# A change to a kernel

A Trainium2 kernel in Tile for eight cores. Each change is traced through the code before it is run; then its result is given, and at the end why.

## The inputs

From the reference program:

~~~python
D_MODEL = 2048
BATCH = 1
SEQ = 512
DEPTH = 2
N_META = 16
BLOCK = 128
PAD_FRONT = BLOCK - N_META
REAL_START = BLOCK
RMS_EPS = 1e-6
NEG_INF = -1e30
LOG_FLOOR = 1e-30
HA = 4
DK_A = 128
DV_A = 128
A_WIDTH = HA * DV_A
CHUNK_A = 16
HB = 16
KVH_B = 2
DH_B = 64
B_WIDTH = HB * DH_B
WINDOW = 128
ROPE_THETA = 10000.0
POOL_WINDOWS = (2, 4, 8, 16)
NG_C = 4
CG_C = 128
C_WIDTH = NG_C * CG_C
MIX_WIDTH = A_WIDTH + B_WIDTH + C_WIDTH
IN_SIZES = (HA * DK_A, HA * DK_A, A_WIDTH, A_WIDTH,
            B_WIDTH, KVH_B * DH_B, KVH_B * DH_B, B_WIDTH,
            C_WIDTH, C_WIDTH)
IN_COLS = sum(IN_SIZES)
kernel_name = "hymba_hgrn2_swa_pool_hybrid"
_drawn_inputs = setup_float32
def setup_float32(seed: int = 0) -> dict:
    key = jax.random.key(0)
    ks = jax.random.split(key, 12)
    f32 = jnp.float32
    return {
        "x": jax.random.normal(ks[0], (BATCH, SEQ, D_MODEL), f32),
        "meta_tokens": jax.random.normal(ks[1], (N_META, D_MODEL), f32),
        "lb_logits": 0.5 * jax.random.normal(ks[2], (DEPTH, HA * DK_A), f32),
        "norm_g": 1.0 + 0.02 * jax.random.normal(ks[3], (DEPTH, D_MODEL), f32),
        "w_in": jax.random.normal(ks[4], (DEPTH, D_MODEL, IN_COLS), f32) * D_MODEL ** -0.5,
        "q_norm_g": 1.0 + 0.02 * jax.random.normal(ks[5], (DEPTH, DH_B), f32),
        "k_norm_g": 1.0 + 0.02 * jax.random.normal(ks[6], (DEPTH, DH_B), f32),
        "attn_sinks": 0.5 * jax.random.normal(ks[7], (DEPTH, HB), f32),
        "hgrn_norm_g": 1.0 + 0.02 * jax.random.normal(ks[8], (DEPTH, DV_A), f32),
        "pool_w": jax.random.normal(ks[9], (DEPTH, NG_C, CG_C, CG_C), f32) * CG_C ** -0.5,
        "pool_scale": 1.0 + 0.02 * jax.random.normal(ks[10], (DEPTH, C_WIDTH), f32),
        "w_out": jax.random.normal(ks[11], (DEPTH, MIX_WIDTH, D_MODEL), f32) * MIX_WIDTH ** -0.5,
    }
def setup_float32(seed=0):
    import zlib
    import numpy as np
    out = dict(_drawn_inputs(seed))
    spreads = {}
    factors = {'lb_logits': 3.598,
     'norm_g': 3.665,
     'q_norm_g': 8.0,
     'k_norm_g': 8.0,
     'attn_sinks': 8.0,
     'hgrn_norm_g': 7.446,
     'pool_scale': 8.0}
    for name, (base, spread) in spreads.items():
        noise = np.random.default_rng([zlib.crc32(name.encode()), seed]).standard_normal(out[name].shape)
        drawn = base * np.exp(spread * noise) if base else spread * noise
        out[name] = __import__('jax').numpy.asarray(drawn.astype(out[name].dtype))
    for name, factor in factors.items():
        out[name] = (out[name] * factor).astype(out[name].dtype)
    return out
def setup_inputs():
    return {k: jnp.asarray(v).astype(jnp.bfloat16) for k, v in setup_float32(0).items()}
~~~

## The kernel

This version passes the check below. Parts that the changes do not touch are left out, as marked.

~~~python
import ml_dtypes
import numpy as np
import concourse.bass as bass
from concourse import mybir
BF = mybir.dt.bfloat16
F32 = mybir.dt.float32
ACT = mybir.ActivationFunctionType
OP = mybir.AluOpType
D = 2048
NM = 16
NT = 528
TS = [272, 256]
T0 = [0, 272]
EPS = 1e-6
FLOOR = 1e-30
NEG = -1e30
WINDOWS = (2, 4, 8, 16)
def input_shard_spec():
    return {"w_out": (None, None, ("core_a", "core_b", "hbm"))}
def _constants():
    bf = ml_dtypes.bfloat16
    c = {}
    c["ident"] = np.eye(128, dtype=np.float32).astype(bf)
    j = np.arange(128)[:, None]
    i = np.arange(128)[None, :]
# ... lines 26 to 62 left out
def kernel(tc, ins, outs):
    nc = tc.nc
    V, S, PE, G = nc.vector, nc.scalar, nc.tensor, nc.gpsimd
# ... lines 66 to 68 left out
    S.preload_act_table_set("natural_log_exp_and_others")
    pool_cm = tc.sbuf_pool(name="per", bufs=1)
    P = pool_cm.__enter__()
    inl_cache = {}
    def inl(name):
        if name not in inl_cache:
            inl_cache[name] = nc.inline_tensor(np.ascontiguousarray(cst[name]), name="c_" + name)
        return inl_cache[name]
    def ptile(shape, dt, name):
        return P.tile(shape, dt, name=name)
    rmix = [[ptile([128, 16, TS[h]], BF, f"rmix{h}") for h in range(2)]] * 2
    xT = [ptile([128, 16, TS[h]], BF, f"xT{h}") for h in range(2)]
    hT1 = xT
    win = [[ptile([128, 16, 128], BF, f"win{l}_{j}") for j in range(6)] for l in range(2)]
    def flat(t):
        return t[:].rearrange("p a b -> p (a b)")
    rss = [ptile([8, TS[h]], F32, f"rss{h}") for h in range(2)]
    gat = [flat(win[0][b]).rearrange("p (r f) -> p r f", r=8) for b in range(4)]
    shared = [t[:] for t in rmix[0]] + [t[:] for t in hT1] + [t[:] for t in rss] + gat
    xm = flat(win[1][4])[0:16]
    xb = [flat(win[1][b]) for b in range(2)]
    ident = ptile([128, 128], BF, "ident")
    nc.scalar.dma_start(out=ident[:], in_=inl("ident")[:])
    rowg = ptile([32, 128], BF, "rowg")
    nc.scalar.dma_start(out=rowg[:], in_=ins["norm_g"].rearrange("l (k p) -> (l k) p", p=128))
    nc.sync.dma_start(out=xm, in_=ins["meta_tokens"][:, :])
    for b in range(2):
        nc.sync.dma_start(out=xb[b], in_=ins["x"][0, b * 128:(b + 1) * 128, :])
    ones_f = ptile([128, 128], F32, "ones_f")
    V.memset(ones_f[:], 1.0)
    ones_b = ptile([128, 128], BF, "ones_b")
    V.memset(ones_b[:], 1.0)
    epsb = ptile([128, 1], F32, "epsb")
    V.memset(epsb[:], EPS)
    wout = [ptile([128, 16, 256], BF, f"wout{l}") for l in range(2)]
    rows = ptile([6, 128], BF, "rows")
    cosT = ptile([128, NT], F32, "cosT")
    sinT = ptile([128, NT], F32, "sinT")
    rotb = ptile([128, 128], BF, "rotb")
    bones = ptile([128, 128], BF, "bones")
    amask = ptile([128, 272], BF, "amask")
    xo = ptile([128, 4, 256], BF, "xo")
    xom = ptile([16, 256], BF, "xom")
    h0 = [ptile([128, 2, TS[h]], BF, f"h0{h}") for h in range(2)]
    h1b = [ptile([128, 2, TS[h]], BF, f"h1b{h}") for h in range(2)]
    def arm(role, cc):
        isA = role == "A"
        r = pid % 4
        nh = 1 if isA else 3
        w_r = [ins["w_in"][l].rearrange("(k p) c -> p k c", p=128) for l in range(2)]
        kv2 = (r // 2) * 64
        if isA:
            cols = [[(512 + r * 128, 128)], [(r * 128, 128)], [(1024 + r * 128, 128)],
                    [(2048 + r * 256, 64), (3072 + kv2, 64)], [(3328 + r * 256, 64), (3200 + kv2, 64)],
# ... lines 123 to 127 left out
        def load_w(l, j):
            o = 0
            for c, n in cols[j]:
                nc.sync.dma_start(out=win[l][j][:, :, o:o + n], in_=w_r[l][:, :, bass.ds(c, n)])
                o += n
        with tc.sbuf_pool(name="arm" + role, bufs=1) as A1, \
                tc.sbuf_pool(name="wk" + role, bufs=2) as W2, \
                tc.psum_pool(name="pj" + role, bufs=2) as PJ, \
                tc.psum_pool(name="pb" + role, bufs=2) as PB:
            sq_ = nc.scalar
            if isA:
                sq_.dma_start(out=rows[0:2, :], in_=ins["lb_logits"][:, bass.ds(r * 128, 128)])
                sq_.dma_start(out=rows[2:4, :], in_=ins["hgrn_norm_g"][:, :])
# ... lines 141 to 149 left out
            gsr = A1.tile([2, 128], BF, name="gsr")
            sinkb = A1.tile([128, 2, nh], BF, name="sinkb")
            h_lo = r * 4 if isA else r * 4 + 1
            sq_.dma_start(out=gsr[:], in_=ins["norm_g"][1:2, bass.ds(co, 256)].rearrange("a (c p) -> (a c) p", p=128))
            ld = nc.sync.dma_start
# ... lines 155 to 168 left out
            if isA:
                lvl = A1.tile([128, 8, 128], BF, name="lvl")
                ld(out=lvl[:], in_=inl("lvl").rearrange("p (n i) -> p n i", n=8))
            else:
                band = A1.tile([128, 400], BF, name="band")
                pw = A1.tile([128, 2, 128], BF, name="pw")
# ... lines 175 to 183 left out
            psg = PB.tile([128, 32], BF, name="psg", tag="mi")
            PE.transpose(psg[:], rowg[:], ident[0:32, 0:32])
            gam = A1.tile([128, 32], F32, name="gam")
            V.tensor_copy(gam[:], psg[:])
            prm = A1.tile([128, 6], F32, name="prm")
            def params():
                psr = PB.tile([128, 6], BF, name="psr", tag="mi")
                PE.transpose(psr[:], rows[:], ident[0:6, 0:6])
                V.tensor_copy(prm[:], psr[:])
            def gcol(l, k):
                return gam[:, l * 16 + k:l * 16 + k + 1]
            nsink = A1.tile([128, 2, nh], F32, name="nsink")
            psink = A1.tile([128, 2, nh], F32, name="psink")
            lb = A1.tile([128, 8], F32, name="lb") if isA else None
            gqs = [4] if isA else [0, 2]
            rotg = [[A1.tile([128, 128], BF, name=f"rotg{l}{t}") for t in range(len(gqs))] for l in range(2)]
            gsel = A1.tile([128, 2], F32, name="gsel")
            def setup2():
                params()
                for l in range(2):
                    for t, c in enumerate(gqs):
                        V.tensor_scalar(out=rotg[l][t][:], in0=rotb[:], scalar1=prm[:, c + l:c + l + 1], scalar2=None, op0=OP.mult)
                V.tensor_scalar(out=nsink[:], in0=sinkb[:], scalar1=-1.0, scalar2=None, op0=OP.mult)
                V.tensor_copy(psink[:], sinkb[:])
                if isA:
                    V.tensor_tensor(out=lb[:, 0:1], in0=prm[:, 0:1], in1=prm[:, 1:2], op=OP.max)
                    V.tensor_scalar(out=lb[:, 1:3], in0=prm[:, 0:2], scalar1=lb[:, 0:1], scalar2=None, op0=OP.subtract)
                    S.activation(out=lb[:, 1:3], in_=lb[:, 1:3], func=ACT.Exp)
                    V.tensor_tensor(out=lb[:, 0:1], in0=lb[:, 1:2], in1=lb[:, 2:3], op=OP.add)
                    V.reciprocal(out=lb[:, 0:1], in_=lb[:, 0:1])
                    V.tensor_tensor(out=lb[:, 3:4], in0=lb[:, 2:3], in1=lb[:, 0:1], op=OP.mult)
                    V.tensor_scalar(out=lb[:, 4:5], in0=lb[:, 3:4], scalar1=-1.0, scalar2=1.0, op0=OP.mult, op1=OP.add)
                    V.tensor_scalar(out=lb[:, 5:6], in0=lb[:, 3:4], scalar1=-1.0, scalar2=None, op0=OP.add)
                    V.tensor_scalar(out=lb[:, 6:7], in0=lb[:, 3:4], scalar1=-1.0, scalar2=FLOOR, op0=OP.mult, op1=OP.add)
                pg = PB.tile([128, 2], BF, name="pg", tag="mi")
                PE.transpose(pg[:], gsr[:], ident[0:2, 0:2])
                V.tensor_copy(gsel[:], pg[:])
            hasLo = True
            hasHi = not isA
            kz, vz = [], []
            for l in range(2):
                kz.append([None, None])
                vz.append([None, None])
                for s in range(2):
                    if (s == 1 and not hasHi):
                        continue
                    kt = A1.tile([128, NT], BF, name=f"kz{l}{s}")
                    vt = A1.tile([128, 5, 128], BF, name=f"vz{l}{s}")
                    G.memset(kt[64 * (1 - s):64 * (1 - s) + 64, :], 0.0)
                    G.memset(vt[:], 0.0)
                    kz[l][s] = kt
                    vz[l][s] = vt
            NPB = 4
            pbuf = [A1.tile([128, 384], BF, name=f"pbuf{i}") for i in range(NPB)]
# ... lines 238 to 240 left out
            rs = [[A1.tile([128, TS[h]], F32, name=f"rs{l}{h}") for h in range(2)] for l in range(2)]
            def xprep(h):
                blocks = [(xm, 16, 0), (xb[0], 128, 16), (xb[1], 128, 144)] if h == 0 else [(xb2[0], 128, 0), (xb2[1], 128, 128)]
                T = TS[h]
                for k in range(16):
                    tag = ("mi", "po", "big")[k % 3]
                    pt = PB.tile([128, T], BF, name="pxt", tag=tag)
                    for t, n, o in blocks:
                        PE.transpose(pt[:, o:o + n], t[:, k * 128:(k + 1) * 128], ident[0:n, 0:n])
                    if k % 3 != 2:
                        V.tensor_scalar(out=xT[h][:, k, :], in0=pt[:], scalar1=gcol(0, k), scalar2=None, op0=OP.mult)
                    else:
                        S.activation(out=xT[h][:, k, :], in_=pt[:], func=ACT.Copy, scale=gcol(0, k))
                    yield 0.3
            def xss(h):
                blocks = [(xm, 16, 0), (xb[0], 128, 16), (xb[1], 128, 144)] if h == 0 else [(xb2[0], 128, 0), (xb2[1], 128, 128)]
                T = TS[h]
                dgs = []
                for t, n, o in blocks:
                    ss = W2.tile([128, 1], F32, name="ss0", bufs=3)
                    if n == 16:
                        V.tensor_tensor_reduce(out=flat(win[1][4])[64:80], in0=t, in1=t, op0=OP.mult, op1=OP.add, scale=1.0,
                                               scalar=0.0, accum_out=ss[0:n, :])
                    else:
                        S.activation(out=flat(win[1][5])[0:n, :], in_=t, func=ACT.Square, accum_out=ss[0:n, :])
                    S.activation(out=ss[0:n, :], in_=ss[0:n, :], func=ACT.Ln, scale=1.0 / D, bias=epsb[0:n, :])
                    S.activation(out=ss[0:n, :], in_=ss[0:n, :], func=ACT.Exp, scale=-0.5)
                    dg = W2.tile([128, 128], F32, name="dg", bufs=3)
                    dgs.append(dg)
                    V.tensor_scalar(out=dg[0:n, 0:n], in0=ident[0:n, 0:n], scalar1=ss[0:n, :], scalar2=None, op0=OP.mult)
                yield 0
                prs = PB.tile([128, T], F32, name="prs", tag="big")
                for (t, n, o), dg in zip(blocks, dgs):
                    PE.matmul(prs[:, o:o + n], lhsT=ones_f[0:n, :], rhs=dg[0:n, 0:n], start=True, stop=True)
                V.tensor_copy(rs[0][h][:], prs[:])
                yield 0
            def hown(h):
                blocks = [(xom[:, :], 16, 0), (xo[:, 0, :], 128, 16), (xo[:, 1, :], 128, 144)] if h == 0 else \
                    [(xo[:, 2, :], 128, 0), (xo[:, 3, :], 128, 128)]
                for c in range(2):
                    pt = PB.tile([128, TS[h]], BF, name="pxo", tag="mi")
                    for t, n, o in blocks:
                        PE.transpose(pt[:, o:o + n], t[:, c * 128:(c + 1) * 128], ident[0:n, 0:n])
                    S.activation(out=h0[h][:, c, :], in_=pt[:], func=ACT.Copy)
            def rs1(h):
                prs = PB.tile([128, TS[h]], F32, name="prs1", tag="big")
                PE.matmul(prs[:], lhsT=ones_f[0:8, :], rhs=rss[h][:], start=True, stop=True)
                S.activation(out=rs[1][h][:], in_=prs[:], func=ACT.Ln, scale=1.0 / D, bias=epsb[:])
                S.activation(out=rs[1][h][:], in_=rs[1][h][:], func=ACT.Exp, scale=-0.5)
            class Fill:
                def __init__(self):
                    self.q = []
                    self.credit = 0.0
                def add(self, *gs):
                    self.q += gs
                def step(self):
                    while self.q:
                        try:
                            return next(self.q[0])
                        except StopIteration:
                            self.q.pop(0)
                    return None
                def pull(self, us):
                    self.credit = min(self.credit, 0.0) + us
                    while self.credit > 0:
                        c = self.step()
                        if c is None:
                            break
                        self.credit -= c
                def until(self, key):
                    while key not in done:
                        assert self.step() is not None, key
                def run(self, g):
                    for c in g:
                        if c:
                            self.pull(c)
                def drain(self):
                    while self.step() is not None:
                        pass
            fill = Fill()
            done = set()
            def proj(l, h, j, dst):
                src = (xT if l == 0 else hT1)[h]
                ps = PJ.tile([128, TS[h]], F32, name="pj", tag="pj")
                order = list(range(16)) if l == 0 else list(range(0, 16, 2)) + list(range(1, 16, 2))
                for i, k in enumerate(order):
                    PE.matmul(ps[:], lhsT=win[l][j][:, k, :], rhs=src[:, k, :], start=(i == 0), stop=(i == 15))
                    if i < 15:
                        yield 0.13
                V.tensor_tensor(out=dst, in0=ps[:], in1=rs[l][h][:], op=OP.mult)
                done.add((l, h, j))
                yield 0.13
            def sigm(x, T, n, name, full=None):
                if full is not None:
                    et = W2.tile([128, T], F32, name=name, bufs=1)
                    e = et[64:128, :]
                    S.activation(out=e, in_=x, func=ACT.Exp, scale=-1.0)
                    V.tensor_scalar(out=e, in0=e, scalar1=1e18, scalar2=None, op0=OP.min)
                    S.activation(out=e, in_=e, func=ACT.Ln, bias=1.0)
                    S.activation(out=e, in_=e, func=ACT.Exp, scale=-1.0)
                    return et
                e = W2.tile(x.shape, F32, name=name)
                S.activation(out=e[:], in_=x, func=ACT.Exp, scale=-1.0)
                V.tensor_scalar(out=e[:], in0=e[:], scalar1=1e18, scalar2=None, op0=OP.min)
                S.activation(out=e[:], in_=e[:], func=ACT.Ln, bias=1.0)
                S.activation(out=e[:], in_=e[:], func=ACT.Exp, scale=-1.0)
                return e
            def ropenorm(l, h, ti, qs):
                T = TS[h]
                o = T0[h]
                sq = W2.tile([128, T], BF, name="rsq")
                S.activation(out=sq[:], in_=qs, func=ACT.Square)
                pss = PB.tile([128, T], F32, name="pss", tag="big")
                yield 0.6
                PE.matmul(pss[:], lhsT=bones[:], rhs=sq[:], start=True, stop=True)
                rst = W2.tile([128, T], F32, name="rst")
                S.activation(out=rst[:], in_=pss[:], func=ACT.Ln, scale=1.0 / 64, bias=epsb[:])
                S.activation(out=rst[:], in_=rst[:], func=ACT.Exp, scale=-0.5)
                prt = PB.tile([128, T], F32, name="prt", tag="big")
                PE.matmul(prt[:], lhsT=rotg[l][ti][:], rhs=qs, start=True, stop=True)
                t1 = W2.tile([128, T], F32, name="t1")
                t2 = W2.tile([128, T], F32, name="t2")
                V.tensor_tensor(out=t2[:], in0=prt[:], in1=sinT[:, o:o + T], op=OP.mult)
                V.scalar_tensor_tensor(out=t1[:], in0=qs, scalar=prm[:, gqs[ti] + l:gqs[ti] + l + 1],
                                       in1=cosT[:, o:o + T], op0=OP.mult, op1=OP.mult)
                V.tensor_tensor(out=t1[:], in0=t1[:], in1=t2[:], op=OP.add)
                yield 1.6
                return t1, rst
            def vprep(l, h, gv):
                vo = 64 if isA else 0
                blks = [(0, 16, 0), (1, 128, 16), (2, 128, 144)] if h == 0 else [(3, 128, 0), (4, 128, 128)]
                for b, n, o in blks:
                    pt = PB.tile([128, 128], BF, name="pvt", tag="mi")
                    PE.transpose(pt[0:n, :], gv[:, o:o + n], ident[:])
                    for s in range(2):
                        if vz[l][s] is not None:
                            S.activation(out=vz[l][s][0:n, b, 64 * s:64 * s + 64], in_=pt[0:n, vo:vo + 64], func=ACT.Copy)
            def attend(l, h, heads, dsts):
# ... lines 379 to 386 left out
                for grp in groups:
# ... lines 388 to 390 left out
                    mx = W2.tile([128, n], F32, name="mx")
                    den = W2.tile([128, n], F32, name="den")
                    es = W2.tile([128, n], F32, name="es")
                    per = n // len(heads)
                    sts = []
                    for i, (b, (qh, side, hi, di)) in enumerate(grp):
                        kk = kz[l][side]
                        ps = PB.tile([128, 272], F32, name="pS", tag="big")
# ... lines 399 to 411 left out
                        st = W2.tile([128, 272], F32, name="sS", bufs=2 if isA else 4)
# ... lines 413 to 419 left out
                    def v3(t):
                        return t[0:nq, :].rearrange("p (a b) -> p a b", b=per)
# ... lines 422 to 434 left out
                    for i in sorted(range(n), key=lambda x: grp[x][0]):
# ... lines 436 to 441 left out
                        pt = PB.tile([128, 3, 128], BF, name="pPT", tag="mi")
                        pT = W2.tile([128, 3, 128], BF, name="pT")
# ... lines 444 to 466 left out
            st_f = [A1.tile([128, 128], F32, name=f"stf{i}") for i in range(2)] if isA else None
            stcnt = [0]
            def hgrn_front(l, h, zqg):
                T = TS[h]
                fill.until((l, h, 0))
                rz = sigm(zqg[:, 0, :], T, 1, "rz")
                yield 0.5
                fill.until((l, h, 1))
                rq = sigm(zqg[:, 1, :], T, 1, "rq")
                yield 1.5
                o16 = 16 if h == 0 else 0
                X = W2.tile([128, 2, T], F32, name="X", bufs=1)
                f = W2.tile([128, T], F32, name="f", bufs=1)
                if l == 0:
                    V.tensor_scalar(out=f[:], in0=rz[:], scalar1=FLOOR, scalar2=None, op0=OP.max)
                    V.tensor_scalar(out=X[:, 0, :], in0=rz[:], scalar1=-1.0, scalar2=1.0, op0=OP.mult, op1=OP.add)
                else:
                    V.tensor_scalar(out=f[:], in0=rz[:], scalar1=lb[:, 4:5], scalar2=lb[:, 6:7], op0=OP.mult, op1=OP.max)
                    V.tensor_scalar(out=f[:], in0=f[:], scalar1=lb[:, 3:4], scalar2=None, op0=OP.add)
                    V.tensor_scalar(out=X[:, 0, :], in0=rz[:], scalar1=lb[:, 5:6], scalar2=lb[:, 4:5], op0=OP.mult, op1=OP.add)
                qf = W2.tile([128, T], F32, name="qf", bufs=1)
                V.tensor_tensor(out=qf[:], in0=zqg[:, 1, :], in1=rq[:], op=OP.mult)
                kq = W2.tile([128, 2, T], BF, name="hkq")
                S.activation(out=kq[:, 0, :], in_=X[:, 0, :], func=ACT.Copy)
                S.activation(out=kq[:, 1, :], in_=qf[:], func=ACT.Copy)
                V.tensor_tensor(out=X[:, 1, :], in0=qf[:], in1=f[:], op=OP.mult)
                Wl = [W2.tile([128, T], BF, name=f"Wl{s}") for s in range(7)]
                tot = f
                xa = X[:]
                for s in range(7):
                    n = 1 << s
                    if s < 4 or h == 1:
                        off, B, toff = 0, T // (2 * n), 0
                    else:
                        off, B, toff = 16, 256 // (2 * n), (16 >> s)
                    sel = bass.AP(tensor=xa.tensor, offset=xa.offset + off,
                                  ap=[list(xa.ap[0]), [2 * n, B], [T + n, 2], [1, n]])
                    V.tensor_copy(Wl[s][:, off:off + 2 * n * B].rearrange("p (b s n) -> p b s n", b=B, s=2), sel)
                    ta = tot[:]
                    tsw = bass.AP(tensor=ta.tensor, offset=ta.offset + toff + 1,
                                  ap=[list(ta.ap[0]), [2, B], [-1, 2], [0, n]])
                    V.tensor_tensor(out=sel, in0=sel, in1=tsw, op=OP.mult)
                    ntot = W2.tile([128, T >> (s + 1)], F32, name=f"tot{s}")
                    nb = T >> (s + 1) if (s < 4 or h == 1) else B
                    noff = 0 if (s < 4 or h == 1) else (16 >> (s + 1))
                    pr = tot[:, toff:toff + 2 * nb].rearrange("p (b s) -> p b s", s=2)
                    V.tensor_tensor(out=ntot[:, noff:noff + nb], in0=pr[:, :, 0], in1=pr[:, :, 1], op=OP.mult)
                    if h == 0 and s == 3:
                        tot16 = ntot
                    tot = ntot
                    yield 0.75
                dec = W2.tile([128, 2, T], BF, name="dec")
                S.activation(out=dec[:], in_=X[:], func=ACT.Copy)
                return kq, Wl, dec, tot
            def hgrn_back(l, h, fr, zqg, vS, dst):
                T = TS[h]
                kq, Wl, dec, tot = fr
                chunks = [(0, 16), (16, 128), (144, 128)] if h == 0 else [(0, 128), (128, 128)]
                po = PB.tile([128, T], F32, name="po", tag="po", bufs=2)
                for ci, (o, n) in enumerate(chunks):
                    meta = n == 16
                    first = meta
                    nlev = 5 if meta else 8
                    pvk = PB.tile([128, 2, 128], BF, name="pvk", tag="mi")
                    PE.transpose(pvk[0:n, 0, :], vS[:, o:o + n], ident[:])
                    PE.transpose(pvk[0:n, 1, :], dec[:, 0, o:o + n], ident[:])
                    yield 0.2
                    vk = W2.tile([128, 2, 128], BF, name="vk")
                    S.activation(out=vk[0:n], in_=pvk[0:n], func=ACT.Copy)
                    am = W2.tile([128, 8, 128], BF, name="am")
                    for hf in range(2):
                        pa = PB.tile([128, 4, 128], F32, name="pa", tag="big")
                        lv = [x for x in range(4 * hf, 4 * hf + 4) if x < nlev]
                        for x in lv:
                            if x == 0:
                                PE.matmul(pa[0:n, 0, 0:n], lhsT=kq[:, 0, o:o + n], rhs=kq[:, 1, o:o + n], start=True, stop=True)
                            else:
                                w = Wl[x - 1][:, o:o + n]
                                PE.matmul(pa[0:n, x - 4 * hf, 0:n], lhsT=w, rhs=w, start=True, stop=True)
                        V.tensor_tensor(out=am[0:n, lv[0]:lv[-1] + 1, 0:n], in0=pa[0:n, 0:len(lv), 0:n],
                                        in1=lvl[0:n, lv[0]:lv[-1] + 1, 0:n], op=OP.mult)
                        yield 0.5
                    if not first:
                        stb = W2.tile([128, 128], BF, name="stb")
                        S.activation(out=stb[:], in_=st_f[stcnt[0] % 2][:], func=ACT.Copy)
                        PE.matmul(po[:, o:o + n], lhsT=stb[:], rhs=dec[:, 1, o:o + n], start=True, stop=False)
                    for x in range(nlev):
                        PE.matmul(po[:, o:o + n], lhsT=vk[0:n, 0, :], rhs=am[0:n, x, 0:n],
                                  start=(first and x == 0), stop=(x == nlev - 1))
                    if not (h == 1 and ci == 1):
                        pst = PB.tile([128, 128], F32, name="pst", tag="mi")
                        PE.matmul(pst[:], lhsT=vk[0:n, 1, :], rhs=vk[0:n, 0, :], start=True, stop=True)
                        if first:
                            V.tensor_copy(st_f[stcnt[0] % 2][:], pst[:])
                        else:
                            tot128 = tot[:, (ci - 1 if h == 0 else ci):(ci if h == 0 else ci + 1)]
                            new = st_f[(stcnt[0] + 1) % 2]
                            V.scalar_tensor_tensor(out=new[:], in0=st_f[stcnt[0] % 2][:], scalar=tot128, in1=pst[:],
                                                   op0=OP.mult, op1=OP.add)
                            stcnt[0] += 1
                fill.until((l, h, 5))
                rg = sigm(zqg[:, 2, :], T, 1, "rz")
                gate = W2.tile([128, T], F32, name="gate", bufs=1)
                V.tensor_tensor(out=gate[:], in0=zqg[:, 2, :], in1=rg[:], op=OP.mult)
                sq = W2.tile([128, T], BF, name="osq", bufs=1)
                S.activation(out=sq[:], in_=po[:], func=ACT.Square)
                yield 0.6
                pss = PB.tile([128, T], F32, name="poss", tag="big")
                PE.matmul(pss[:], lhsT=ones_b[:], rhs=sq[:], start=True, stop=True)
                rst = W2.tile([128, T], F32, name="orst", bufs=1)
                S.activation(out=rst[:], in_=pss[:], func=ACT.Ln, scale=1.0 / 128, bias=epsb[:])
                S.activation(out=rst[:], in_=rst[:], func=ACT.Exp, scale=-0.5)
                G.tensor_tensor(out=gate[:], in0=gate[:], in1=rst[:], op=OP.mult)
                V.scalar_tensor_tensor(out=dst, in0=po[:], scalar=prm[:, 2 + l:3 + l], in1=gate[:], op0=OP.mult, op1=OP.mult)
            sems = cc.sems
            mixed = {}
            def projA(l, h, d):
                T = TS[h]
                d["zqg"] = W2.tile([128, 3, T], F32, name="zqg")
                gs = [proj(l, h, t, d["zqg"][:, t, :]) for t in range(2)]
                for nm, j in (("vS", 2), ("qk", 3), ("gv", 4)):
                    d[nm] = W2.tile([128, T], BF, name=nm)
                    gs.append(proj(l, h, j, d[nm][:]))
                gs.append(proj(l, h, 5, d["zqg"][:, 2, :]))
                return gs
            def mixA(l, h, d):
                T = TS[h]
                o = T0[h]
                qk, gv, zqg, vS = d["qk"], d["gv"], d["zqg"], d["vS"]
                fr = yield from hgrn_front(l, h, zqg)
                fill.until((l, h, 3))
                t1, rst = yield from ropenorm(l, h, 0, qk[:])
                qh = W2.tile([128, T], BF, name="qh")
                V.tensor_tensor(out=qh[:], in0=t1[:], in1=rst[:], op=OP.mult)
                V.tensor_copy(kz[l][0][0:64, o:o + T], qh[64:128, :])
                fill.until((l, h, 4))
                vprep(l, h, gv)
                gr = sigm(gv[:], T, 1, "gr")
                gg = W2.tile([128, T], F32, name="gg", bufs=1)
                V.tensor_tensor(out=gg[0:64], in0=gv[0:64], in1=gr[0:64], op=OP.mult)
                pa = PB.tile([128, T], F32, name="pat", tag="po", bufs=2)
                yield from attend(l, h, [(qh, 0, 0, 0)], [(pa, {}, 0)])
                m1 = W2.tile([128, T], BF, name="m1")
                lo = 16 if (h == 0 and l == 1) else 0
                V.tensor_tensor(out=m1[0:64, lo:T], in0=pa[0:64, lo:T], in1=gg[0:64, lo:T], op=OP.mult)
                if lo:
                    V.memset(m1[0:64, 0:lo], 0.0)
                send(l, h, "m1", m1)
                m0 = W2.tile([128, T], BF, name="m0")
                yield from hgrn_back(l, h, fr, zqg, vS, m0[:])
                send(l, h, "m0", m0)
            def projB(l, h, d):
                T = TS[h]
                gs = []
                for nm, j in (("kq", 0), ("q2", 1), ("gv", 2), ("u", 3)):
                    d[nm] = W2.tile([128, T], BF, name=nm)
                    gs.append(proj(l, h, j, d[nm][:]))
                d["gs"] = W2.tile([128, 3, T], F32, name="gs")
                gs.append(proj(l, h, 4, d["gs"][:, 1, :]))
                gs.append(proj(l, h, 5, d["gs"][:, 2, :]))
                return gs
            def mixB(l, h, d):
                T = TS[h]
                o = T0[h]
                lo = 16 if (h == 0 and l == 1) else 0
                kq, q2, gv, u, gs = d["kq"], d["q2"], d["gv"], d["u"], d["gs"]
                fill.until((l, h, 0))
                t1, rst = yield from ropenorm(l, h, 0, kq[:])
                qh1 = W2.tile([128, T], BF, name="qh1")
                V.tensor_tensor(out=qh1[:], in0=t1[:], in1=rst[:], op=OP.mult)
                V.tensor_copy(kz[l][0][0:64, o:o + T], qh1[0:64, :])
                V.tensor_copy(kz[l][1][64:128, o:o + T], qh1[0:64, :])
                fill.until((l, h, 1))
                t1, rst = yield from ropenorm(l, h, 1, q2[:])
                qh2 = W2.tile([128, T], BF, name="qh2")
                V.tensor_tensor(out=qh2[:], in0=t1[:], in1=rst[:], op=OP.mult)
                fill.until((l, h, 2))
                vprep(l, h, gv)
                yield 0.4
                g0 = sigm(gv[64:128, :], T, 1, "g0", gv)
                V.tensor_tensor(out=gs[64:128, 0, :], in0=gv[64:128, :], in1=g0[64:128], op=OP.mult)
                m1 = W2.tile([128, T], BF, name="m1")
                m2 = W2.tile([128, T], BF, name="m2")
                pa1 = PB.tile([128, T], F32, name="pa1", tag="po", bufs=2)
                yield from attend_sub(l, h, [(qh1, 1, 0)], pa1, 1, 0)
                V.tensor_tensor(out=m1[64:128, lo:T], in0=pa1[64:128, lo:T], in1=gs[64:128, 0, lo:T], op=OP.mult)
                if lo:
                    V.memset(m1[64:128, 0:lo], 0.0)
                send(l, h, "m1", m1)
                fill.until((l, h, 3))
                blks = [(0, 16, 0), (1, 128, 16), (2, 128, 144)] if h == 0 else [(3, 128, 0), (4, 128, 128)]
                py = PB.tile([128, T], F32, name="py", tag="po", bufs=2)
                for b, n, ob in blks:
                    pz = PB.tile([128, 128], F32, name="pz", tag="mi")
                    PE.matmul(pz[0:n, :], lhsT=u[:, ob:ob + n], rhs=pw[:, l, :], start=True, stop=True)
                    z = zt[l][b % 2]
                    if b == 0:
                        z = zm[l]
                    V.tensor_copy(z[0:n, :], pz[0:n, :])
                    yield 0.5
                    if b == 0:
                        PE.matmul(py[:, 0:16], lhsT=z[0:16, :], rhs=band[0:16, 384:400], start=True, stop=True)
                    else:
                        zp = zm[l] if b == 1 else zt[l][(b - 1) % 2]
                        if b == 1:
                            PE.matmul(py[:, ob:ob + 128], lhsT=zp[0:16, :], rhs=band[0:16, 256:384], start=True, stop=False)
                        else:
                            PE.matmul(py[:, ob:ob + 128], lhsT=zp[:], rhs=band[:, 128:256], start=True, stop=False)
                        PE.matmul(py[:, ob:ob + 128], lhsT=z[:], rhs=band[:, 0:128], start=False, stop=True)
                fill.until((l, h, 4))
                fill.until((l, h, 5))
                rr = sigm(gs[:, 1:3, :], T, 2, "rr")
                V.tensor_tensor(out=gs[:, 1:3, :], in0=gs[:, 1:3, :], in1=rr[:], op=OP.mult)
                m0 = W2.tile([128, T], BF, name="m0")
                V.scalar_tensor_tensor(out=m0[:], in0=py[:], scalar=prm[:, 4 + l:5 + l], in1=gs[:, 1, :], op0=OP.mult, op1=OP.mult)
                send(l, h, "m0", m0)
                pa2 = PB.tile([128, T], F32, name="pa2", tag="po", bufs=2)
                yield from attend_sub(l, h, [(qh2, 0, 1), (qh2, 1, 2)], pa2, 1, 1)
                V.tensor_tensor(out=m2[:, lo:T], in0=pa2[:, lo:T], in1=gs[:, 2, lo:T], op=OP.mult)
                if lo:
                    V.memset(m2[:, 0:lo], 0.0)
                send(l, h, "m2", m2)
            def attend_sub(l, h, heads, pacc, lastside, base):
                nonlocal nsink, psink
                keep = (nsink, psink)
                k0 = heads[0][2]
                nsink = nsink[:, :, k0:k0 + len(heads)]
                psink = psink[:, :, k0:k0 + len(heads)]
                yield from attend(l, h, [(q, s, i, 0) for q, s, i in heads], [(pacc, {}, lastside)])
                nsink, psink = keep
            if not isA:
                zt = [[A1.tile([128, 128], BF, name=f"zt{l}{i}") for i in range(2)] for l in range(2)]
                zm = [A1.tile([16, 128], BF, name=f"zm{l}") for l in range(2)]
            def send(l, h, nm, m):
                buf = rmix[l][h]
                base = (l * 2 + h) * 2
                sa, sb = sems[base], sems[base + 1]
                kw = dict(repeat="R p f -> S p R f")
                if nm == "m0":
                    lo = 0 if isA else 8
                    cc.remote_dma_broadcast_einops(buf[:, lo:lo + 8, :], m[:], remote_sem=sa, **kw)
                elif nm == "m1":
                    p0, lo = (0, 4) if isA else (64, 0)
                    cc.remote_dma_broadcast_einops(buf[p0:p0 + 64, lo:lo + 8, :], m[p0:p0 + 64, :], remote_sem=sb, **kw)
                else:
                    cc.remote_dma_broadcast_einops(buf[:, 4:12, :], m[:], remote_sem=sb, **kw)
            def recv_mix(l, h):
                buf = rmix[l][h]
                base = (l * 2 + h) * 2
                cc.wait_inc(sems[base], 16, acquire=[buf[:]])
                cc.wait_inc(sems[base + 1], 24, acquire=[buf[:]])
            KORD = [(k, k) for k in range(4)] + [(12 + k, 12 + k) for k in range(4)] + \
                   [(4 + 2 * k, 4 + k) for k in range(4)] + [(5 + 2 * k, 8 + k) for k in range(4)]
            def hv(h, c):
                return hT1[h][:].rearrange("p (r c) t -> p c r t", c=2)[:, c]
            def outproj0(h):
                recv_mix(0, h)
                T = TS[h]
                buf = rmix[0][h]
                hg = W2.tile([128, 2, T], BF, name="hg", bufs=1)
                sq = W2.tile([128, 2, T], BF, name="hsq", bufs=1)
                for c in range(2):
                    ps = PJ.tile([128, T], F32, name="pO", tag="pj")
                    for i, (k, sl) in enumerate(KORD):
                        yield 0.13
                        PE.matmul(ps[:], lhsT=wout[0][:, k, c * 128:(c + 1) * 128], rhs=buf[:, sl, :], start=(i == 0), stop=(i == 15))
                    hf = W2.tile([128, T], F32, name="hf")
                    V.tensor_tensor(out=hf[:], in0=ps[:], in1=h0[h][:, c, :], op=OP.add)
                    S.activation(out=hg[:, c, :], in_=hf[:], func=ACT.Copy, scale=gsel[:, c:c + 1])
                    S.activation(out=sq[:, c, :], in_=hf[:], func=ACT.Square)
                    cc.remote_dma_broadcast_einops(hv(h, c), hg[:, c, :], remote_sem=sems[8 + 3 * h + c],
                                                   repeat="R p f -> S p R f")
                    V.tensor_copy(h1b[h][:, c, :], hf[:])
                for _ in range(8):
                    yield 0.13
                pss = PB.tile([128, T], F32, name="phs", tag="big")
                for c in range(2):
                    PE.matmul(pss[:], lhsT=ones_b[:], rhs=sq[:, c, :], start=(c == 0), stop=(c == 1))
                ssr = W2.tile([1, T], F32, name="ssr", bufs=1)
                V.tensor_copy(ssr[:], pss[0:1, :])
                s2 = sems[10 + 3 * h]
                cc.remote_dma_broadcast_einops(rss[h][:], ssr[:], remote_sem=s2, repeat="R p f -> S (R p) f")
                for c in range(2):
                    cc.wait_inc(sems[8 + 3 * h + c], 16, acquire=[hv(h, c)])
                cc.wait_inc(s2, 16, acquire=[rss[h][:]])
                yield 0
            def outproj1(h):
                recv_mix(1, h)
                buf = rmix[1][h]
                for bb in range(2):
                    b = 2 * h + bb
                    o = (16 if h == 0 else 0) + bb * 128
                    ps = PJ.tile([128, 256], F32, name="pF", tag="pj")
                    for i, (k, sl) in enumerate(KORD):
                        yield 0.13
                        PE.matmul(ps[:], lhsT=buf[:, sl, o:o + 128], rhs=wout[1][:, k, :], start=(i == 0), stop=False)
                    for c in range(2):
                        PE.matmul(ps[:, c * 128:(c + 1) * 128], lhsT=h1b[h][:, c, o:o + 128], rhs=ident[:], start=False, stop=(c == 1))
                    ob = W2.tile([128, 256], BF, name="ob")
                    S.activation(out=ob[:], in_=ps[:], func=ACT.Copy)
                    s = sems[14 + b]
                    cc.remote_dma_broadcast_einops(gat[b], ob[:], remote_sem=s, repeat="R p f -> S p R f")
                    cc.wait_inc(s, 16, acquire=[gat[b]])
                    nc.sync.dma_start(out=out[0, b * 128:(b + 1) * 128, :], in_=gat[b].rearrange("p r f -> p (r f)"))
            mix = mixA if isA else mixB
            prj = projA if isA else projB
            def exhaust(g):
                for _ in g:
                    pass
            def chain(gs):
                for g in gs:
                    yield from g
            def later(f, *a):
                f(*a)
                yield 0.0
            with tc.manual_schedule(engines={mybir.EngineType.PE}):
                d00, d01, d10, d11 = {}, {}, {}, {}
                p00, p01 = prj(0, 0, d00), prj(0, 1, d01)
                exhaust(xprep(0))
                x0 = xss(0)
                next(x0)
                exhaust(xprep(1))
                exhaust(x0)
                x1 = xss(1)
                next(x1)
                setup2()
                for j in range(6):
                    load_w(1, j)
                nc.sync.dma_start(out=wout[1][:], in_=ins["w_out"][1].rearrange("(k p) c -> p k c", p=128))
                exhaust(p00[0])
                exhaust(x1)
                for j in range(6):
                    if j:
                        fill.add(p00[j])
                    fill.add(p01[j])
                fill.run(mix(0, 0, d00))
                fill.add(later(hown, 0), later(hown, 1), outproj0(0))
                m = mix(0, 1, d01)
                fill.run(m)
                fill.drain()
                rs1(0)
                p10 = prj(1, 0, d10)
                fill.add(*p10[:3], outproj0(1), *p10[3:])
                fill.run(mix(1, 0, d10))
                fill.drain()
                rs1(1)
                p11 = prj(1, 1, d11)
                fill.add(*p11)
                fill.run(mix(1, 1, d11))
                fill.drain()
                exhaust(outproj1(0))
                exhaust(outproj1(1))
    with tc.collective(replica_groups=[list(range(8))], shared_outs=shared, sems=18) as cc:
        with tc.If(pid < 4) as cmp:
            arm("A", cc)
        with cmp.Else():
            arm("B", cc)
    pool_cm.__exit__(None, None, None)
~~~

## The check

Each version is built for the chip and then run in the instruction-level simulator with its race detector on. The run must end, and the outputs must be finite and agree with the reference within bounds. A version can fail by a data race, a semaphore race, a deadlock, NaN or inf, wrong values, a read of memory that it has not written, or a refusal by the build. The simulator fills memory that was never written with NaN and refuses most reads of bytes that still belong to an earlier tile. Tile gives a tile its slot at its first write; tiles of one tag take their slots in the order in which the code first writes them, while other ready work may be reordered; a deadlock over slots is found when the kernel is built. The race detector takes semaphore waits and drains, with what follows from them, as order. Queue order serves between TensorE's matmuls and transposes, except in the row-tile case below; on another engine it does not order a compute instruction's write after an earlier compute instruction's read, whatever the distance. It also counts as data races, when nothing orders them, two engines on one PSUM bank and 32-partition quadrant, reads included; two matmuls from different row tiles of one tiling mode into one bank and quadrant; and two Pool instructions in which different Q7 cores both read or both write the same 16 partitions, the cores being counted from each operand's start partition. A wait on an engine's compute instruction covers its earlier compute instructions. Most reads of SBUF or PSUM bytes last written under another tensor's name are refused, padding included.

## Change 1, to the kernel above

~~~diff
--- before.py
+++ after.py
@@ -98,6 +98,8 @@
     V.memset(ones_f[:], 1.0)
     ones_b = ptile([128, 128], BF, "ones_b")
     V.memset(ones_b[:], 1.0)
+    warm = ptile([128, 512], BF, "warm")
+    V.memset(warm[:], 1.0)
     epsb = ptile([128, 1], F32, "epsb")
     V.memset(epsb[:], EPS)
     wout = [ptile([128, 16, 256], BF, f"wout{l}") for l in range(2)]
@@ -244,10 +246,10 @@
                 T = TS[h]
                 for k in range(16):
                     tag = ("mi", "po", "big")[k % 3]
-                    pt = PB.tile([128, T], BF, name="pxt", tag=tag)
+                    pt = PB.tile([128, T], F32, name="pxt", tag=tag)
                     for t, n, o in blocks:
-                        PE.transpose(pt[:, o:o + n], t[:, k * 128:(k + 1) * 128], ident[0:n, 0:n])
-                    if k % 3 != 2:
+                        PE.matmul(pt[:, o:o + n], lhsT=t[:, k * 128:(k + 1) * 128], rhs=ident[0:n, 0:n], start=True, stop=True)
+                    if k % 2 == 0:
                         V.tensor_scalar(out=xT[h][:, k, :], in0=pt[:], scalar1=gcol(0, k), scalar2=None, op0=OP.mult)
                     else:
                         S.activation(out=xT[h][:, k, :], in_=pt[:], func=ACT.Copy, scale=gcol(0, k))
@@ -592,8 +594,7 @@
             def mixA(l, h, d):
                 T = TS[h]
                 o = T0[h]
-                qk, gv, zqg, vS = d["qk"], d["gv"], d["zqg"], d["vS"]
-                fr = yield from hgrn_front(l, h, zqg)
+                qk, gv, zqg, vS, fr = d["qk"], d["gv"], d["zqg"], d["vS"], d["fr"]
                 fill.until((l, h, 3))
                 t1, rst = yield from ropenorm(l, h, 0, qk[:])
                 qh = W2.tile([128, T], BF, name="qh")
@@ -615,6 +616,21 @@
                 m0 = W2.tile([128, T], BF, name="m0")
                 yield from hgrn_back(l, h, fr, zqg, vS, m0[:])
                 send(l, h, "m0", m0)
+            def frontA(l, h, d):
+                d["fr"] = yield from hgrn_front(l, h, d["zqg"])
+            def frontB(l, h, d):
+                T = TS[h]
+                o = T0[h]
+                fill.until((l, h, 0))
+                t1, rst = yield from ropenorm(l, h, 0, d["kq"][:])
+                qh1 = d["qh1"] = W2.tile([128, T], BF, name="qh1")
+                V.tensor_tensor(out=qh1[:], in0=t1[:], in1=rst[:], op=OP.mult)
+                V.tensor_copy(kz[l][0][0:64, o:o + T], qh1[0:64, :])
+                V.tensor_copy(kz[l][1][64:128, o:o + T], qh1[0:64, :])
+                fill.until((l, h, 1))
+                t1, rst = yield from ropenorm(l, h, 1, d["q2"][:])
+                qh2 = d["qh2"] = W2.tile([128, T], BF, name="qh2")
+                V.tensor_tensor(out=qh2[:], in0=t1[:], in1=rst[:], op=OP.mult)
             def projB(l, h, d):
                 T = TS[h]
                 gs = []
@@ -629,17 +645,7 @@
                 T = TS[h]
                 o = T0[h]
                 lo = 16 if (h == 0 and l == 1) else 0
-                kq, q2, gv, u, gs = d["kq"], d["q2"], d["gv"], d["u"], d["gs"]
-                fill.until((l, h, 0))
-                t1, rst = yield from ropenorm(l, h, 0, kq[:])
-                qh1 = W2.tile([128, T], BF, name="qh1")
-                V.tensor_tensor(out=qh1[:], in0=t1[:], in1=rst[:], op=OP.mult)
-                V.tensor_copy(kz[l][0][0:64, o:o + T], qh1[0:64, :])
-                V.tensor_copy(kz[l][1][64:128, o:o + T], qh1[0:64, :])
-                fill.until((l, h, 1))
-                t1, rst = yield from ropenorm(l, h, 1, q2[:])
-                qh2 = W2.tile([128, T], BF, name="qh2")
-                V.tensor_tensor(out=qh2[:], in0=t1[:], in1=rst[:], op=OP.mult)
+                gv, u, gs, qh1, qh2 = d["gv"], d["u"], d["gs"], d["qh1"], d["qh2"]
                 fill.until((l, h, 2))
                 vprep(l, h, gv)
                 yield 0.4
@@ -653,6 +659,8 @@
                 if lo:
                     V.memset(m1[64:128, 0:lo], 0.0)
                 send(l, h, "m1", m1)
+                pa2 = PB.tile([128, T], F32, name="pa2", tag="po", bufs=2)
+                yield from attend_sub(l, h, [(qh2, 0, 1), (qh2, 1, 2)], pa2, 1, 1)
                 fill.until((l, h, 3))
                 blks = [(0, 16, 0), (1, 128, 16), (2, 128, 144)] if h == 0 else [(3, 128, 0), (4, 128, 128)]
                 py = PB.tile([128, T], F32, name="py", tag="po", bufs=2)
@@ -663,7 +671,7 @@
                     if b == 0:
                         z = zm[l]
                     V.tensor_copy(z[0:n, :], pz[0:n, :])
-                    yield 0.5
+                    yield 0.4
                     if b == 0:
                         PE.matmul(py[:, 0:16], lhsT=z[0:16, :], rhs=band[0:16, 384:400], start=True, stop=True)
                     else:
@@ -673,19 +681,16 @@
                         else:
                             PE.matmul(py[:, ob:ob + 128], lhsT=zp[:], rhs=band[:, 128:256], start=True, stop=False)
                         PE.matmul(py[:, ob:ob + 128], lhsT=z[:], rhs=band[:, 0:128], start=False, stop=True)
-                fill.until((l, h, 4))
                 fill.until((l, h, 5))
                 rr = sigm(gs[:, 1:3, :], T, 2, "rr")
                 V.tensor_tensor(out=gs[:, 1:3, :], in0=gs[:, 1:3, :], in1=rr[:], op=OP.mult)
-                m0 = W2.tile([128, T], BF, name="m0")
-                V.scalar_tensor_tensor(out=m0[:], in0=py[:], scalar=prm[:, 4 + l:5 + l], in1=gs[:, 1, :], op0=OP.mult, op1=OP.mult)
-                send(l, h, "m0", m0)
-                pa2 = PB.tile([128, T], F32, name="pa2", tag="po", bufs=2)
-                yield from attend_sub(l, h, [(qh2, 0, 1), (qh2, 1, 2)], pa2, 1, 1)
                 V.tensor_tensor(out=m2[:, lo:T], in0=pa2[:, lo:T], in1=gs[:, 2, lo:T], op=OP.mult)
                 if lo:
                     V.memset(m2[:, 0:lo], 0.0)
                 send(l, h, "m2", m2)
+                m0 = W2.tile([128, T], BF, name="m0")
+                V.scalar_tensor_tensor(out=m0[:], in0=py[:], scalar=prm[:, 4 + l:5 + l], in1=gs[:, 1, :], op0=OP.mult, op1=OP.mult)
+                send(l, h, "m0", m0)
             def attend_sub(l, h, heads, pacc, lastside, base):
                 nonlocal nsink, psink
                 keep = (nsink, psink)
@@ -776,45 +781,57 @@
             def chain(gs):
                 for g in gs:
                     yield from g
+            def mid(p, f):
+                for _ in range(14):
+                    yield next(p)
+                f()
+                yield from p
             def later(f, *a):
                 f(*a)
                 yield 0.0
+            front = frontA if isA else frontB
             with tc.manual_schedule(engines={mybir.EngineType.PE}):
                 d00, d01, d10, d11 = {}, {}, {}, {}
                 p00, p01 = prj(0, 0, d00), prj(0, 1, d01)
+                pw_ = PB.tile([128, 512], F32, name="pwm", tag="big")
+                for i in range(14):
+                    PE.matmul(pw_[:], lhsT=ones_b[:], rhs=warm[:], start=True, stop=True)
                 exhaust(xprep(0))
-                x0 = xss(0)
+                x0, x1 = xss(0), xss(1)
                 next(x0)
+                exhaust(mid(p00[0], lambda: exhaust(x0)))
                 exhaust(xprep(1))
-                exhaust(x0)
-                x1 = xss(1)
                 next(x1)
                 setup2()
                 for j in range(6):
                     load_w(1, j)
                 nc.sync.dma_start(out=wout[1][:], in_=ins["w_out"][1].rearrange("(k p) c -> p k c", p=128))
-                exhaust(p00[0])
-                exhaust(x1)
-                for j in range(6):
-                    if j:
-                        fill.add(p00[j])
-                    fill.add(p01[j])
+                exhaust(mid(p01[0], lambda: exhaust(x1)))
+                for j in range(1, 6):
+                    fill.add(p00[j], p01[j])
+                fill.run(front(0, 0, d00))
+                fill.run(front(0, 1, d01))
                 fill.run(mix(0, 0, d00))
-                fill.add(later(hown, 0), later(hown, 1), outproj0(0))
+                fill.add(later(hown, 0), later(hown, 1))
                 m = mix(0, 1, d01)
+                for _ in range(4):
+                    fill.pull(next(m))
+                fill.add(outproj0(0))
                 fill.run(m)
                 fill.drain()
-                rs1(0)
                 p10 = prj(1, 0, d10)
-                fill.add(*p10[:3], outproj0(1), *p10[3:])
+                p11 = prj(1, 1, d11)
+                fill.add(mid(p10[0], lambda: rs1(0)), p10[1], p10[2], outproj0(1), *p10[3:])
+                fill.add(mid(p11[0], lambda: rs1(1)), *p11[1:])
+                fill.run(front(1, 0, d10))
                 fill.run(mix(1, 0, d10))
+                fill.run(front(1, 1, d11))
+                m = mix(1, 1, d11)
+                for _ in range(3):
+                    fill.pull(next(m))
+                fill.add(outproj1(0))
+                fill.run(m)
                 fill.drain()
-                rs1(1)
-                p11 = prj(1, 1, d11)
-                fill.add(*p11)
-                fill.run(mix(1, 1, d11))
-                fill.drain()
-                exhaust(outproj1(0))
                 exhaust(outproj1(1))
     with tc.collective(replica_groups=[list(range(8))], shared_outs=shared, sems=18) as cc:
         with tc.If(pid < 4) as cmp:
~~~

### Trace

1. The diff, in order.
 - `warm` [128,512] BF, 1024 B per partition, memset on Vector.
 - `xprep`: `pxt` becomes F32, transposes become matmuls, and the evacuating engine goes by `k % 2`.
 - `mixA`/`mixB`: fronts move to `frontA`/`frontB`; `fr`, `qh1` and `qh2` pass through `d`.
 - `mixB`: `pa2` and its attend move ahead of `py`; `until(4)` goes; `m2` is sent before `m0`.
 - `mid` is new. The driver adds 14 warm matmuls into `pwm` (tag `big`), runs both layer-0 fronts first, creates `p11` early, moves `rs1` inside projections, and puts `outproj1(0)` under `mix(1,1)`.

2. `warm`: `V.memset(warm[:], 1.0)` writes all of it, and `ones_b` is also memset. `pwm` is 512 × 4 = 2048 B, one bank, with 512 moving columns, which is the limit. All 14 matmuls have `start=True`, and nothing reads the result. The slot is free after the last matmul, so the `big` tiles that follow can be written. The pool growth is 1024 B; the total cannot be formed, since lines are left out.

3. `xprep`: does the matmul give the transpose? `lhsT=t[:, k*128:(k+1)*128]` is [n,128] and `rhs=ident[0:n,0:n]`, so the output is [128,n] = t.T at columns `o:o+n`. For h=0 the columns are 0:16, 16:144 and 144:272, covering 272 (1088 B, one bank). F32 in PSUM is what a matmul writes. Each `start=True` clears the bank's bits but not its data, as the Trainium skill's PSUM page states, and nothing accumulates, so the earlier columns stay. The K=16 matmul starts at partition 0 and the K=128 ones use the whole array: not two row tiles of one mode. k=0 is read by Vector, k=1 by Scalar, k=15 by Scalar; each tile has one reader, and the slot turns over after it.

4. `mid(p00[0], lambda: exhaust(x0))`: 14 `next` calls issue matmuls i=0..13 into a `pj` bank. `x0` then writes `prs` in a `big` bank and `V.tensor_copy(rs[0][0])`. Matmuls 14 and 15 and the multiply by `rs[0][0]` follow. The open accumulation is in another bank, so its bits survive. `x1` likewise writes `rs[0][1]` before the multiply of `p01[0]`. `dg` and `ss0` have 3 buffers: `x0` uses three and is exhausted before `next(x1)` takes two. `load_w(1, j)` comes after both first steps of `xss` and both `xprep`, so the reads of `xm` and `xb` precede it in code and are tracked on the `win` tiles.

5. Do two fronts at once run out of slots? A: `hkq`, `Wl0..6`, `tot0..6` and `dec` have two buffers: (0,0) takes one, (0,1) the other. `X`, `f` and `qf` have one; they end in `dec`, the first tree step and the multiply into `X[:, 1, :]`, all within the front. `rz` of (0,1) is read inside its front, so `rz` in `hgrn_back(0,0)` finds a slot. `front(1,0)` follows `mix(0,1)`, by which time both sets are read. B: `qh1` and `qh2` hold two; the third follows `mix(0,0)`. `t1`, `t2`, `rst` and `rsq` are used up between calls. No cycle.

6. `p11` created before `mix(1,0)`: `zqg` is in write order d00, d01, d10, d11. d11's first write needs d01's slot, last read in `hgrn_back(0,1)`, which is before the drain. `gv`, `qk`, `vS`, `kq`, `u` and `gs` go the same way. In the queue `outproj0(1)` stands before `mid(p11[0], ...)`, so the waits for `hT1[1]` and `rss[1]` precede the projection and `rs1(1)`. `rs1(0)` needs `rss[0]`, awaited in `outproj0(0)`, drained earlier. Each `rs1` comes before its projection's multiply.

7. `mixB`, tag `po`, two slots: `pa1` slot 0, `pa2` slot 1, `py` slot 0 after the Vector multiply into `m1`. The next `pa1` takes `pa2`'s slot after the `m2` multiply. Every release precedes the need in code and asks for no later PE instruction. `until(5)` covers 4: the queue is drained from its head and j=4 stands ahead of j=5. `rr` therefore reads both written parts of `gs`. `attend_sub` restores `nsink` and `psink` before the next use; no queued generator uses them.

8. `frontB(0,1)` writes `kz` columns 272:528 before `attend(0,0)`. Its columns are disjoint from h=0's 0:272. The attend reads are left out; a dependency on one tile is tracked anyway, and `vz` is unchanged in order.

9. Semaphores: mix uses 0..7, `outproj0` 8..13, `outproj1` 14..17, each waited for once. `sems[base+1]` gets `m1` and `m2` in any order up to 24; swapping `m2` and `m0` changes neither count.

10. Does early `outproj1(0)` overwrite live data? It broadcasts into `gat[0]` and `gat[1]`, which are `win[0][0]` and `win[0][1]` on every core. A sender first passes `recv_mix(1, 0)`, hence every core has sent (1,0). That send depends on `proj(1,0)`, whose matmuls stand on TensorE after the drained `p01`. The skill's TensorE page states matmuls complete in program order, and a wait on one covers earlier ones. So all layer-0 reads of `win[0]` are over.

11. The aliased `rmix` and `hT1`: a layer-1 h send needs `hT1[h]` from all cores for both c, made after each core's `outproj0(h)` read of `rmix`. Writing `hT1[1]` over `xT[1]` needs `recv_mix(0,1)`, and the `m0`, `m1` and `m2` sends together depend on all six projections. Both orders hold.

12. Cross-core hang: a wait for `gat[0]` inside `mix(1,1)` needs every core's `ob`, which needs (1,0) sends and `h1b[0]`. No core's `ob` for b=0,1 waits on `recv_mix(1,1)`, which comes in `outproj1(1)` at the end. `fill.pull(next(m))` needs numeric yields; A gives 0.6 and 1.6 first, B 0.4, and then `attend`, whose yields are left out.

13. Weighing: no fault found. The riskiest new access is the early remote write into `gat[0]`/`gat[1]`, closed by `recv_mix(1, h)` before it together with TensorE program order. What remains is the SBUF total and the hidden yields of `attend`. The forecast is a pass.

Verdict before the run: it passes the check (chance of passing: 82 in 100).

### Result

The version passed the check.

## Why change 1 passed

A near version read memory that it had not written, or went out of bounds:

~~~text
concourse.bass_interp.WorkerFailure: Worker process crashed during simulation: 1 (exit code 1), 2 (exit code 1), 3 (exit code 1), 4 (exit code 1), 5 (exit code 1), 6 (exit code 1), 7 (exit code 1), 8 (exit code 1)
Worker 1 raised RuntimeError: Attempt to read data for sbuf tensor rs00_224 (id: 63) accessed memory that's uninitialized
(The other workers' errors are in this exception's `raised`, and on stderr.)
~~~

From that version to this one:

~~~diff
--- before.py
+++ after.py
@@ -782,4 +782,9 @@
                 for g in gs:
                     yield from g
+            def mid(p, f):
+                for _ in range(14):
+                    yield next(p)
+                f()
+                yield from p
             def later(f, *a):
                 f(*a)
@@ -795,6 +800,5 @@
                 x0, x1 = xss(0), xss(1)
                 next(x0)
-                exhaust(p00[0])
-                exhaust(x0)
+                exhaust(mid(p00[0], lambda: exhaust(x0)))
                 exhaust(xprep(1))
                 next(x1)
@@ -803,6 +807,5 @@
                     load_w(1, j)
                 nc.sync.dma_start(out=wout[1][:], in_=ins["w_out"][1].rearrange("(k p) c -> p k c", p=128))
-                exhaust(p01[0])
-                exhaust(x1)
+                exhaust(mid(p01[0], lambda: exhaust(x1)))
                 for j in range(1, 6):
                     fill.add(p00[j], p01[j])
@@ -819,6 +822,6 @@
                 p10 = prj(1, 0, d10)
                 p11 = prj(1, 1, d11)
-                fill.add(p10[0], later(rs1, 0), p10[1], p10[2], outproj0(1), *p10[3:])
-                fill.add(p11[0], later(rs1, 1), *p11[1:])
+                fill.add(mid(p10[0], lambda: rs1(0)), p10[1], p10[2], outproj0(1), *p10[3:])
+                fill.add(mid(p11[0], lambda: rs1(1)), *p11[1:])
                 fill.run(front(1, 0, d10))
                 fill.run(mix(1, 0, d10))
~~~

The easiest break is the read `V.tensor_tensor(out=dst, in0=ps[:], in1=rs[l][h][:], op=OP.mult)` that ends each `proj`. For the first projection (j=0) of each layer and half, the scale it reads is now made inside that same projection; the later ones find it already written. The deciding rule comes from the code and the message: a reader written ahead of its writer has no earlier write to depend on, so `rs` must be written earlier in code order.

`mid` keeps this right. `proj` yields after each of matmuls i=0 to 14, so 14 `next` calls issue i=0 to 13. Then `f()` exhausts `x0`, whose `V.tensor_copy(rs[0][h][:], prs[:])` fills rs00. Only then come i=14, i=15 and the multiply. `rs1(0)` and `rs1(1)` are placed likewise in `p10[0]` and `p11[0]`.

The near version ran `exhaust(p00[0])` and then `exhaust(x0)`, so the multiply preceded the only write. The message names `rs00_224`, which is `rs{l}{h}` with l=0, h=0; the message does not name the instruction, but in the printed code only that multiply reads `rs[0][0]`, and the one in `p00[0]` is the only one placed before the write. `p01[0]`, `p10[0]` and `p11[0]` had the same inverted order there; no run shows those failing, because the first read stopped it. The earlier passing kernel was protected by `exhaust(x0)` before `exhaust(p00[0])`, `exhaust(x1)` before any `p01`, and `rs1` before each layer-1 projection.

On a chip. No chip run of this version is shown, and a pass in the simulator leaves that open.

The trace in hindsight. Step 4 decided it: 14 calls reach matmul i=13, `rs[0][0]` is written, and the multiply follows; step 6 does the same for `rs1`. The recounts agree: 1088 B for `pxt` at 272 columns, 2048 B for `pwm`, 16 on the `m0` semaphore, 24 on the `m1`/`m2` one, slots 0 to 17 in use. Steps 8 and 12 rested partly on the left-out body of `attend`, and step 2 left the SBUF total open. The pass settles those for the check: the space fits, the pulls get usable yields, and the early broadcast into `gat[0]` and `gat[1]` raised no race.

To carry over. When work is interleaved between generators, count the yields of the consumer and check that the producer of each buffer it reads is written, in code order, before the step that performs the read.
